# A change to a kernel

A Trainium2 kernel in raw Bass. Each change is traced through the code before it is run; then its result is given, and at the end why.

## The inputs

From the reference program:

~~~python
D_MODEL = 1024
BATCH = 1
SEQ = 512
DEPTH = 2
GRID_W = 64
CTX_LEN = 256
W_CONV = D_MODEL
W_LRU = D_MODEL
W_EVEN = W_CONV + W_LRU
N_LRU_HEADS = 8
LRU_HEAD_DIM = W_LRU // N_LRU_HEADS
CONV_WIDTH = 31
CONV_PAD = (15, 15)
SHORT_CONV_WIDTH = 4
SHORT_CONV_PAD = (2, 1)
LRU_C = 8.0
W_POOL = 2 * D_MODEL
POOL_WINDOWS = (2, 4, 8, 16)
N_POOL_GROUPS = len(POOL_WINDOWS)
POOL_GROUP_DIM = W_POOL // N_POOL_GROUPS
N_EVEN = (DEPTH + 1) // 2
N_ODD = DEPTH // 2
RMS_EPS = 1e-6
LN_EPS = 1e-5
DEPTH_2 = 1
HEAD_DIM = 64
BRANCH_W = D_MODEL // 4
N_BRANCH = 4
N_HEADS = BRANCH_W // HEAD_DIM
SC_K = 3
SB_BLOCK = 128
SSM_GROUPS = 2
SSM_STATE = 64
SSM_CONV_K = 4
SSM_CHUNK = 256
SSM_CONV_DIM = BRANCH_W + 2 * SSM_GROUPS * SSM_STATE
MOBA_BLOCK = 256
MOBA_TOPK = 3
MOBA_QCHUNK = 128
SEQ_MULTIPLE = 256
FFN_HIDDEN = ((8 * D_MODEL + 3 * 256 - 1) // (3 * 256)) * 256
W_A_IN = 3 * BRANCH_W
W_B_IN = 3 * BRANCH_W
W_C_IN = BRANCH_W + SSM_CONV_DIM + N_HEADS
W_D_IN = 3 * BRANCH_W
def setup_inputs(seed=0):
    out = dict(first_inputs(seed))
    for name, value in second_inputs(seed + 1).items():
        if name != "x":
            out[name + "_2"] = value
    return out
def setup_inputs(seed=0):
    import zlib
    import numpy as np
    out = dict(_drawn_inputs(seed))
    spreads = {}
    factors = {'ev_conv_b': 8.0,
     'ev_ln_g': 4.342,
     'ev_ln_b': 8.0,
     'ev_b_r': 8.0,
     'ev_b_i': 8.0,
     'ssm_conv_b_2': 5.173,
     'ssm_d_2': 8.0,
     'ssm_norm_g_2': 7.145,
     'norm2_g_2': 4.775,
     'final_g_2': 2.884}
    for name, (base, spread) in spreads.items():
        noise = np.random.default_rng([zlib.crc32(name.encode()), seed]).standard_normal(out[name].shape)
        drawn = base * np.exp(spread * noise) if base else spread * noise
        out[name] = __import__('jax').numpy.asarray(drawn.astype(out[name].dtype))
    for name, factor in factors.items():
        out[name] = (out[name] * factor).astype(out[name].dtype)
    return out
~~~

## The kernel

This version passes the check below. Parts that the changes do not touch are left out, as marked.

~~~python
import numpy as np
import concourse.bass as bass
from concourse import mybir
from contextlib import ExitStack
P = 128
D = 1024
T = 512
TC = 256
NT = D // P
NB = T // P
MOD_RING = 2
RING = 4
AHEAD = 3
QUARTERS = 4
KC = 8
CW = KC * P
CONV_K, SCONV_K, SSM_K, SHORT_K = 31, 4, 4, 3
# ... lines 18 to 35 left out
SCALE = HD ** -0.5
def vector_columns():
    at, cols = 0, {}
    for name, n in (
# ... lines 40 to 44 left out
        ("ssm_d", 2), ("ssm_norm_g", 2), ("norm2_g", NT), ("final_g2", NT), ("w_dt", NT * NH), ("pick", 2), ("pick4", NH),
    ):
        cols[name] = at
        at += n
    return cols, at
VC, NVEC = vector_columns()
# ... lines 51 to 59 stand in the diff
    for g in range(POOL_LEVELS):
        if g == 0:
            s += [("u", g, t) for t in range(4)] + [("g", g, t) for t in range(4)]
# ... lines 63 to 80 left out
NAMES = chunk_names()
C = {n: k for k, n in enumerate(NAMES)}
# ... lines 83 to 121 left out
    def did(self, ins):
        ins.then_inc(self.sem, 1)
        self.n += 1
        return self.n
    def wait(self, n=None):
        self.engine.wait_ge(self.sem, self.n if n is None else n)
# ... lines 128 to 145 left out
def program(nc, grep, wts, modr, modt, crep, vecs, consts, x_in, ctx_in, out):
    ctx = ExitStack()
    base0 = (nc.sbuf_base + 31) // 32 * 32
    K = 1024
# ... lines 150 to 154 left out
    X = at("X", NT * T, 48 * K)
    h_hi = at("h_hi", NT * T, 64 * K, F32R)
    h_lo = at("h_lo", NT * T, 80 * K, F32R)
# ... lines 158 to 161 left out
    cst = at("cst", 512, o_cst)
# ... lines 163 to 177 left out
    def bank(b, w=512, o=0):
        return banks[:, b * 512 + o:b * 512 + o + w]
    S = {n: ctx.enter_context(nc.semaphore("s_" + n)) for n in SEMS}
    s_raw = [ctx.enter_context(nc.semaphore(f"s_raw{s}")) for s in range(RING)]
    s_mod0 = [ctx.enter_context(nc.semaphore(f"s_mod0_{j}")) for j in range(4)]
    s_rep = [ctx.enter_context(nc.semaphore(f"s_rep{s}")) for s in range(2)]
    s_mraw = [ctx.enter_context(nc.semaphore(f"s_mraw{s}")) for s in range(MOD_RING)]
    def tile(t, f, w=T, stride=None, o=0):
        stride = w if stride is None else stride
        return t[:, f * stride + o:f * stride + o + w]
    def col(name, k=0):
        return vec[:, VC[name] + k:VC[name] + k + 1]
# ... lines 190 to 218 left out
    ctx_x = at("ctx_x", NT * TC, o_tr)
    sq = (aa[0], aa[1], at("sq2", T, o_tr - 4 * K), tg)
    csq = at("csq", NT * TC, area)
# ... lines 222 to 227 stand in the diff
    assert o_sga + 64 * K <= o_tr
    modv0 = small[:, 16:64]
    modv1 = small[:, 64:88]
    g0, g0c, g1 = small[:, 88:96], small[:, 96:104], small[:, 104:112]
# ... lines 232 to 235 left out
    eps_rms, eps_ln = small[:, 352:353], small[:, 353:354]
    eps_sq = small[:, 387:388]
    cb2, gn, nsp8 = small[:, 354:362], small[:, 362:370], small[:, 370:386]
    cs3 = cs.rearrange("p (k m) -> p k m", m=32)
    pick = cols("pick", 2)
# ... lines 241 to 247 stand in the diff
    dg, rc = rstd_b, small[:, 192:200]
    hs_pair, s_one = small[:, 388:390], small[:, 389:390]
    h_pair = small[:, 390:392]
# ... lines 251 to 286 left out
    av_hi, av_lo = p("av_hi", 16, F32R), p("av_lo", 16, F32R)
    dtv, av, acs, mx, nl = p("dtv", 16), p("av", 16), p("acs", 16), p("mx", NB), p("nl", NB)
# ... lines 289 to 292 left out
    yt = [at(f"yt{k}", T, o_2 + 2 * K * k) for k in range(2)]
# ... lines 294 to 333 left out
    def sp():
        e = nc.sync
        def replicas(i):
            e.wait_ge(S["uu"], i + 1)
            if i > 1:
                e.wait_ge(S["mm"], C["cw", i - 2] + 1)
# ... lines 340 to 344 left out
        e.wait_ge(s_mod0[QUARTERS - 1], 16)
        for c in range(RING, N_CHUNKS):
# ... lines 347 to 350 left out
            else:
                e.wait_ge(S["lo"], N_SPLIT[c - RING] + 1)
# ... lines 353 to 357 left out
    def pool():
        e = nc.gpsimd
        e.dma_start(vec[:, :], vecs).then_inc(S["vec"], 16)
        e.dma_start(cst[:, :], consts[:, 0:512]).then_inc(S["cst"], 16)
        e.wait_ge(s_mod0[QUARTERS - 1], 16)
        e.dma_start(csb[:, :], crep).then_inc(S["crep"], 16)
        e.wait_ge(S["norm_lo"], 2 * NT)
# ... lines 365 to 375 left out
    def act():
        e = nc.scalar
        own = Own(e, S["a"])
        fn = e.activation
# ... lines 380 to 386 left out
        def ahead(*name):
            hi(C[name] + AHEAD)
        def product(*name):
            e.wait_ge(S["mm"], C[name] + 1)
# ... lines 391 to 393 left out
        def root(n, dst, b, eps, d, w=T):
            e.wait_ge(S["fsum"], n - 2)
            fn(dst, bank(b, w), ACT.Sqrt, bias=eps, scale=1.0 / d).then_inc(S["f_sq"], 1)
        def token_root(n, o, src, eps):
            e.wait_ge(S["fsum"], n - 2)
            fn(rc[:, o:o + NB], src, ACT.Sqrt, bias=eps, scale=1.0 / D).then_inc(S["f_sq"], 1)
        def norm_high(q, w, hi_t, shift, tmps):
            for k in range(NT):
                e.wait_ge(S["norm_t"], NT * q + k + 1)
                if shift is None:
                    fn(tile(hi_t, k, w), tmps[k % 3][:, 0:w], ACT.Copy).then_inc(S["norm_hi"], 1)
                else:
                    fn(tile(hi_t, k, w), tmps[k % 3][:, 0:w], ACT.Identity, bias=shift(k)).then_inc(S["norm_hi"], 1)
        for j in range(2):
            e.dma_start(X[:, j * 4 * T:(j + 1) * 4 * T], x_in[:, j * 4 * T:(j + 1) * 4 * T]).then_inc(S["x1" if j else "x"], 16)
        e.dma_start(ctx_x[:, :], ctx_in).then_inc(S["ctx"], 16)
        for j in range(QUARTERS):
# ... lines 411 to 420 left out
        fn(tmp16[1], tmp16[1], ACT.Exp, scale=-1.0).then_inc(S["sp_e"], 1)
        for n in range(NT):
# ... lines 423 to 433 stand in the diff
            fn(tile(rows0, j), bank(5), ACT.Copy).then_inc(S["rows_c"], 1)
        def first_high(n):
# ... lines 436 to 445 stand in the diff
        hi(1)
        for j in range(QUARTERS):
            e.wait_ge(S["norm_t"], 4 * j + 4)
            for n in range(4 * j, 4 * j + 4):
                first_high(n)
                if n % 4 == 1 and j < QUARTERS - 1:
                    rows_copy(j + 1)
            if j < 2:
                hi(2 + j)
        e.wait_ge(S["crep"], 16)
        fn(csb[:, :], csb[:, :], ACT.Silu).then_inc(S["csb"], 1)
        def head_input(I, b):
            if I:
                e.wait_ge(S["conv"], I)
            else:
                e.wait_ge(S["pad"], 1)
            if I > NT:
                e.wait_ge(S["thr"], I)
            w = len_of(I)
            fn(xp[:, 2:2 + w], bank(b, w), ACT.Copy).then_inc(S["xp"], 1)
        def head_high(I):
            e.wait_ge(S["conv"], I + 1)
            if I > NT:
                product("gx", I - NT - 1)
            elif I == NT:
                product("gc", NT - 1)
            elif I > 1:
                product("gc", I - 2)
            fn(part(u_hi, I), part(u, I), ACT.Copy).then_inc(S["uhi"], 1)
        def head_gates(I, gates):
# ... lines 476 to 478 left out
            for k in range(2):
# ... lines 480 to 482 left out
                own.did(fn(tr[k][:, 0:w], gates[2 * k], ACT.Tanh, bias=at_c(144), scale=0.5))
                m = fn(ti[k][:, 0:w], gates[2 * k + 1], ACT.Tanh, bias=at_c(160), scale=0.5)
# ... lines 485 to 487 left out
                fn(aa[k][:, 0:w], tr[k][:, 0:w], ACT.Exp, bias=at_c(128), scale=at_c(128))
                fn(th_of(I, k), tr[k][:, 0:w], ACT.Tanh, bias=at_c(112), scale=at_c(112))
                fn(tr[k][:, 0:w], tr[k][:, 0:w], ACT.Exp, bias=at_c(370), scale=at_c(370)).then_inc(S["e2"], 1)
        def head_roots(I):
            for k in range(2):
                e.wait_ge(S["mv"], 2 * I + k + 1)
                fn(th_of(I, k), th_of(I, k), ACT.Sqrt, scale=0.25).then_inc(S["sq"], 1)
        def gate(i):
            product("vg", i)
# ... lines 497 to 516 stand in the diff
            if i < NT - 1:
                head_high(i + 1)
            head_roots(i)
        def convolved(i):
            product("cw", i)
            fn(tile(U, i, T, UW), bank(3), ACT.Identity, bias=cb2[:, i:i + 1]).then_inc(S["cpe"], 1)
        for i in range(NT):
            ahead("xb", i)
            product("xb", i)
            head_input(NT + i, 0)
            head_high(NT + i)
# ... lines 528 to 530 left out
            product("gb", i)
            if i:
                e.wait_ge(S["yblo"], i)
            fn(tg[:, :], bank(1), ACT.Tanh, scale=0.5).then_inc(S["tgt"], 1)
# ... lines 535 to 537 left out
            fn(tile(sga, i), bank(2), ACT.Tanh, scale=0.5).then_inc(S["sgat"], 1)
# ... lines 539 to 547 left out
        for k in range(NT + 1):
            if k < NT:
# ... lines 550 to 552 left out
                fn(ti[0][:, :] if k == 0 else tr[k % 2][:, :], tile(U, k, T, UW), ACT.Square).then_inc(S["usq"], 1)
# ... lines 554 to 560 left out
        for k in range(NT + 1):
# ... lines 562 to 565 left out
            if k < NT:
                e.wait_ge(S["yln"], k + 1)
                fn(s_c[k % 3], s_b[k % 3], ACT.Silu, bias=col("ln_b", k)).then_inc(S["ysil"], 1)
            if k > 0:
                e.wait_ge(S["yga"], k)
                fn(tile(h_hi, k - 1), s_b[(k - 1) % 3], ACT.Copy).then_inc(S["yhi"], 1)
        for f in range(NT):
# ... lines 573 to 579 left out
            fn(s1[:, :] if f == 0 else sqa[:, :], tile(X, f), ACT.Square).then_inc(S["xsq"], 1)
            e.wait_ge(S["norm_t"], 2 * NT + f + 1)
# ... lines 582 to 584 left out
        e.wait_ge(S["rb"], 1)
        fn(rbs1[:, :], bank(6), ACT.Copy).then_inc(S["rbs"], 1)
        for k in range(NT):
            if k == 4:
                ahead("u", 0, 1)
            e.wait_ge(S["norm_t"], 3 * NT + k + 1)
            fn(tile(h_hi, k), n_t1[k % 3], ACT.Identity, bias=modv1[:, k:k + 1]).then_inc(S["norm_hi"], 1)
        for g in range(POOL_LEVELS):
# ... lines 593 to 602 left out
            def gate(t):
                product("g", g, t)
                if g:
                    e.wait_ge(S["gylo"], 4 * (g - 1) + t + 1)
                fn(sg[t][:, :], bank(2 + t % 2), ACT.Silu).then_inc(S["gsil"], 1)
# ... lines 608 to 740 left out
        def stick():
            sp_, zz = ew[:2]
            for h in range(NH):
# ... lines 744 to 747 left out
                fn(ww[:, :], wide, ACT.Abs, scale=SCALE).then_inc(S["st_abs"], 1)
# ... lines 749 to 751 left out
                fn(ww[:, :], zz[:, :], ACT.Ln, bias=1.0).then_inc(S["st_ln"], 1)
# ... lines 753 to 769 left out
        def moba():
            pm, pT, o = ew
            e.wait_ge(S["yb_lo"], 2)
            for h in range(NH):
# ... lines 774 to 776 left out
                for b in range(NB):
                    m = fn(blk(pm, NB - 1 - b, (b + 1) * P), pblk(NB - 1 - b, (b + 1) * P), ACT.Exp, bias=mx[:, b:b + 1],
                           scale=SCALE, accum_out=nl[:, b:b + 1])
# ... lines 780 to 798 left out
        def mamba():
            gm, dk = ew[0], (ew[1], ew[2])
# ... lines 801 to 803 left out
            fn(tmp16[1], tmp16[1], ACT.Exp, scale=-1.0).then_inc(S["sp_e"], 1)
            e.wait_ge(S["dts"], 1)
            fn(av[:, :], cols("a_log", NB * NH), ACT.Exp).then_inc(S["dte"], 1)
# ... lines 807 to 809 left out
            fn(av_hi[:, :], av[:, :], ACT.Copy).then_inc(S["dte"], 1)
            yield
            for g in range(2):
# ... lines 813 to 817 left out
                for h in (2 * g, 2 * g + 1):
                    e.wait_ge(S["ma_d"], h + 1)
                    fn(dk[h % 2][:, :], dk[h % 2][:, :], ACT.Exp).then_inc(S["ma_e"], 1)
                    yield
                    if h % 2:
# ... lines 823 to 829 stand in the diff
                yield
        run(inputs_qkv(0))
        products = strand(inputs_a(), inputs_qkv(1), inputs_c(), merge(0, 0), merge(1, 1), merge(2, 3))
# ... lines 833 to 838 left out
        for f in range(NT):
# ... lines 840 to 843 left out
            fn(s1[:, :] if f == 0 else sqa[:, :], tile(X, f), ACT.Square).then_inc(S["xsq"], 1)
            e.wait_ge(S["wg"], f + 1)
            fn(tile(h_hi, f), xg[f % 2], ACT.Copy).then_inc(S["whi"], 1)
# ... lines 847 to 861 left out
        for tb in range(NB):
            for g in (2 * tb, 2 * tb + 1):
                e.wait_ge(S["res"], 3 * NT + g + 1)
                fn(fs[g % 2][:, :], tile(Xt, g), ACT.Square, accum_out=fsq[:, g:g + 1]).then_inc(S["xsq"], 1)
            e.wait_ge(S["xsum"], 2 * NT - 3 + tb + 1)
            fn(rsq[:, tb:tb + 1], fsq[:, 2 * tb:2 * tb + 1], ACT.Sqrt, bias=eps_rms, scale=1.0 / D).then_inc(S["f_sq"], 1)
    def dve():
        e = nc.vector
        own = Own(e, S["v"])
        tt, ts, stt = e.tensor_tensor, e.tensor_scalar, e.scalar_tensor_tensor
        def lo(c):
            if c >= N_CHUNKS or WHOLE[c]:
                return
            e.wait_ge(S["hi"], N_SPLIT[c] + 1)
            w = WIDTH[c]
            tt(slot(w_lo, c, 0, w), slot(raw, c, 0, w), slot(w_hi, c, 0, w).bitcast(F32), ALU.subtract).then_inc(S["lo"], 1)
        def ahead(*name):
            lo(C[name] + AHEAD)
        def product(*name):
            e.wait_ge(S["mm"], C[name] + 1)
        def low(dst, src, hi_ap):
            return tt(dst, src, hi_ap.bitcast(F32), ALU.subtract)
        def softplus16(n, src, sign):
            z, x, s, sq_, acc, t = tmp16
            if n > 1:
                ts(z, src, sign, None, ALU.mult).then_inc(S["sp_z"], 1)
# ... lines 888 to 896 left out
            own.did(ts(acc, sq_, 1.0 / 15, None, ALU.mult))
            for k in (13, 11, 9, 7, 5, 3):
                own.wait()
                own.did(stt(acc, acc, 1.0 / k, sq_, ALU.add, ALU.mult))
            own.wait()
            own.did(stt(acc, acc, 1.0, s, ALU.add, ALU.mult))
            own.wait()
            own.did(ts(z, z, 0.0, None, ALU.max))
            own.wait()
            return acc, z
        def inverse(n, dst):
            e.wait_ge(S["f_sq"], n)
            own.did(e.reciprocal(dst, dst))
            own.wait()
        def conditioning(n):
            e.wait_ge(s_mraw[n % MOD_RING], 16 * (n // MOD_RING + 1))
# ... lines 913 to 919 stand in the diff
            for j in range(NB):
                ts(dg[:, j * P:(j + 1) * P], ident, rc[:, o + j:o + j + 1], None, ALU.mult).then_inc(S["dg"], 1)
        def norm_low(q, src, w, r, gain, shift, hi_t, lo_t, tmps):
            for k in range(NT + 1):
                if k < NT:
                    if k > 2:
                        e.wait_ge(S["norm_lo"], NT * q + k - 2)
                    stt(tmps[k % 3][:, 0:w], tile(src, k, w), gain(k), r, ALU.mult, ALU.mult).then_inc(S["norm_t"], 1)
                if k > 0:
                    j = k - 1
                    e.wait_ge(S["norm_hi"], NT * q + j + 1)
                    if shift is None:
                        low(tile(lo_t, j, w), tmps[j % 3][:, 0:w], tile(hi_t, j, w)).then_inc(S["norm_lo"], 1)
                    else:
                        stt(tile(lo_t, j, w), tmps[j % 3][:, 0:w], shift(j), tile(hi_t, j, w).bitcast(F32),
                            ALU.add, ALU.subtract).then_inc(S["norm_lo"], 1)
# ... lines 936 to 946 left out
        ts(tmp16[0], cols("lam", 2 * NT), -1.0, None, ALU.mult).then_inc(S["sp_z"], 1)
        acc, z = softplus16(1, cols("lam", 2 * NT), -1.0)
        own.did(stt(sp4, acc, 2.0, z, ALU.mult, ALU.add))
        own.wait()
        own.did(ts(nsp4, sp4, -4.0, None, ALU.mult))
        own.did(ts(hb_r, cols("b_r", 2 * NT), 0.5, None, ALU.mult))
        own.did(ts(hb_i, cols("b_i", 2 * NT), 0.5, None, ALU.mult))
        own.did(ts(cb2, cols("conv_b", NT), 2.0, None, ALU.mult))
        own.did(tt(gn, cols("final_g", NT), cols("norm1_g", NT), ALU.mult))
# ... lines 956 to 971 stand in the diff
            mb = cols("mod_b", 2 * NT).rearrange("p (a k two) -> p a k two", a=2, two=1)
            src = bank(6, 4 * NT).rearrange("p (a k two) -> p a k two", a=2, two=2)
            for q in range(2):
                tt(mv0[:, 0:2, k0:k0 + 2, q:q + 1], src[:, :, k0:k0 + 2, q:q + 1], mb[:, :, k0:k0 + 2, :], ALU.add).then_inc(S["norm_t"], 1)
            e.wait_ge(S["norm_t"], 4 * j + 2)
            for q, dst in enumerate((g0, g0c)):
                stt(third(dst[:, k0:k0 + 2]), mv0[:, 1, k0:k0 + 2, q:q + 1], 1.0, third(cols("norm_g", 2, k0)),
# ... lines 979 to 985 stand in the diff
                tt(tile(ctx_x, k, TC), tile(ctx_x, k, TC), bank(3, TC), ALU.mult).then_inc(S["x_prep"], 1)
# ... lines 987 to 1006 stand in the diff
            w, uI = len_of(I), part(u, I)
            e.wait_ge(S["xp"], I + 1)
            if I > NT:
                e.wait_ge(S["yblo"], I - NT)
            own.did(ts(uI, xp[:, 0:w], sw(0), col("sconv_b", I % NT), ALU.mult, ALU.add))
            for k in range(1, SCONV_K):
                own.wait()
                m = stt(uI, xp[:, k:k + w], sw(k), uI, ALU.mult, ALU.add)
# ... lines 1015 to 1017 left out
        def head_low(I):
            e.wait_ge(S["uhi"], I + 1)
            low(part(u_lo, I), part(u, I), part(u_hi, I)).then_inc(S["ulo"], 1)
        def head_drive(I):
            w = len_of(I)
            for k in range(2):
                e.wait_ge(S["e2"], 2 * I + k + 1)
                stt(th_of(I, k), tr[k][:, 0:w], 1.0, th_of(I, k), ALU.add, ALU.mult).then_inc(S["mv"], 1)
                own.did(stt(ti[k][:, 0:w], ti[k][:, 0:w], 1.0, part(u, I), ALU.add, ALU.mult))
        def head_scan(I, init):
            w = len_of(I)
            for k in range(2):
                e.wait_ge(S["sq"], 2 * I + k + 1)
# ... lines 1031 to 1046 left out
        e.wait_ge(S["norm_lo"], 2 * NT)
        own.did(e.memset(u3[:, :, 0:HALO], 0.0))
        own.did(e.memset(u3[:, :, HALO + T:UW], 0.0))
        own.did(e.memset(ctx_state, 0.0))
        own.did(e.memset(csum[:, :], 0.0))
        for k in range(2):
# ... lines 1053 to 1059 stand in the diff
            if i == 0:
                ahead("xc", 0)
                head_conv(0)
                head_low(0)
# ... lines 1064 to 1070 stand in the diff
                head_low(i + 1)
            head_scan(i, lambda k: 0.0)
            for k in range(2):
                m = e.tensor_copy(ctx_state[:, 2 * i + k:2 * i + k + 1], tr[k][:, (TC - 1, 0)[k]:(TC, 1)[k]])
# ... lines 1075 to 1084 left out
        for i in range(NT):
# ... lines 1086 to 1092 left out
            stt(tg[:, :], tg[:, :], 1.0, bank(1), ALU.add, ALU.mult).then_inc(S["sgb"], 1)
# ... lines 1094 to 1097 left out
            stt(tile(sga, i), tile(sga, i), 1.0, bank(2), ALU.add, ALU.mult).then_inc(S["sga"], 1)
# ... lines 1099 to 1109 left out
            stt(u[:, :], u[:, :], 0.5, tg[:, :], ALU.mult, ALU.mult).then_inc(S["yact"], 1)
# ... lines 1111 to 1114 left out
            low(tile(yb_lo, i), u[:, :], tile(yb_hi, i)).then_inc(S["yblo"], 1)
# ... lines 1116 to 1121 left out
        e.wait_ge(S["fsum"], 1)
        ts(mu, bank(0), 1.0 / D, None, ALU.mult).then_inc(S["ymu"], 1)
# ... lines 1124 to 1138 left out
        for k in range(NT + 2):
# ... lines 1140 to 1143 left out
            if k < NT:
                if k > 2:
                    e.wait_ge(S["yalo"], k - 2)
                stt(s_b[k % 3], tile(U, k, T, UW), col("ln_g", k), rs, ALU.mult, ALU.mult).then_inc(S["yln"], 1)
            if 0 < k <= NT:
                e.wait_ge(S["ysil"], k)
                stt(s_b[(k - 1) % 3], s_c[(k - 1) % 3], 0.5, tile(sga, k - 1), ALU.mult, ALU.mult).then_inc(S["yga"], 1)
            if k > 1:
                e.wait_ge(S["yhi"], k - 1)
                low(tile(h_lo, k - 2), s_b[(k - 2) % 3], tile(h_hi, k - 2)).then_inc(S["yalo"], 1)
        def plain_low(k):
            e.wait_ge(S["norm_hi"], 2 * NT + k + 1)
            low(tile(p_lo, k), gxt[k % 3][:, :], tile(p_hi, k)).then_inc(S["norm_lo"], 1)
        for f in range(NT):
# ... lines 1158 to 1160 left out
            stt(tile(X, f), bank(BANK_OF[f]), modv0[:, 32 + 2 * f:33 + 2 * f], tile(X, f), ALU.mult, ALU.add).then_inc(S["res"], 1)
            if f > 2:
                e.wait_ge(S["norm_lo"], 2 * NT + f - 2)
            e.wait_ge(S["res"], f + 1)
            ts(gxt[f % 3][:, :], tile(X, f), g1[:, f:f + 1], None, ALU.mult).then_inc(S["norm_t"], 1)
# ... lines 1166 to 1180 left out
            stt(tile(h_lo, k), n_t1[k % 3], modv1[:, k:k + 1], tile(h_hi, k).bitcast(F32), ALU.add, ALU.subtract).then_inc(S["norm_lo"], 1)
# ... lines 1182 to 1190 left out
                stt(n_t1[k % 3], tile(X, k), g1[:, k:k + 1], rbs1[:, :], ALU.mult, ALU.mult).then_inc(S["norm_t"], 1)
# ... lines 1192 to 1260 left out
            low(tile(e_lo, k), gxt[k % 3][:, :], tile(e_hi, k)).then_inc(S["norm_lo"], 1)
# ... lines 1262 to 1269 left out
            ts(gxt[f % 3][:, :], tile(X, f), gn[:, f:f + 1], None, ALU.mult).then_inc(S["norm_t"], 1)
# ... lines 1271 to 1296 left out
            stt(n_t2[k % 3], tile(X, k), gn[:, k:k + 1], rbs, ALU.mult, ALU.mult).then_inc(S["norm_t"], 1)
        def hybrid_low(k):
            e.wait_ge(S["norm_hi"], 5 * NT + k + 1)
            low(tile(h_lo, k), n_t2[k % 3], tile(h_hi, k)).then_inc(S["norm_lo"], 1)
# ... lines 1301 to 1303 left out
        def inputs_a():
            for t in range(2):
# ... lines 1306 to 1312 left out
                for k in range(SHORT_K):
                    if k:
                        own.wait()
                    src, wk = cpad[t][:, 1 + k:1 + k + T], col("conv_a_w", t * SHORT_K + k)
# ... lines 1317 to 1324 left out
                low(tile(y_lo, t), ct[t][:, :], tile(y_hi, t)).then_inc(S["ya_lo"], 1)
                yield
        def inputs_c():
# ... lines 1328 to 1330 left out
            for t in range(4):
# ... lines 1332 to 1335 left out
                for k in range(SSM_K):
                    src, wk = cpad[t % 2][:, k:k + T], col("ssm_conv_w", t * SSM_K + k)
# ... lines 1338 to 1347 left out
        def merge(n, br):
            for half in range(2):
# ... lines 1350 to 1354 left out
                for j in range(6):
# ... lines 1356 to 1367 left out
                    if n == 3 and j > 1:
                        f = 4 * half + j - 2
                        e.wait_ge(S["mhi"], f + 1)
                        low(tile(m_lo, f), tile(M, f), tile(m_hi, f)).then_inc(S["mlo"], 1)
                yield
        def stick():
            sp_, zz = ew[:2]
            for h in range(NH):
# ... lines 1376 to 1394 left out
                low(sp_lo[:, :], sp_[:, :], sp_hi[h % 2][:, :]).then_inc(S["st_sp"], 1)
# ... lines 1396 to 1404 left out
                if h % 2:
                    t = h // 2
                    e.wait_ge(S["yb_hi"], t + 1)
                    low(tile(y_lo, 2 + t), sp_[:, 0:T], tile(y_hi, 2 + t)).then_inc(S["yb_lo"], 1)
                yield
        def moba():
            pm, pT, o = ew
            for h in range(NH):
                e.wait_ge(S["mo_qk"], h + 1)
                for b in range(NB):
                    dg = pblk(NB - 1 - b, P, b * P)
                    own.did(tt(dg, dg, neg, ALU.add))
                    own.wait()
# ... lines 1418 to 1423 stand in the diff
                for b in range(NB):
# ... lines 1425 to 1431 stand in the diff
                    t = h // 2
                    e.wait_ge(S["yd_hi"], t + 1)
                    low(tile(y_lo, 6 + t), tile(o, t), tile(y_hi, 6 + t)).then_inc(S["yd_lo"], 1)
                yield
        def mamba():
            gm, dk = ew[0], (ew[1], ew[2])
            def decays(h):
                for dst, src in ((abc_hi, av_hi), (abc_lo, av_lo)):
                    m = e.tensor_copy(dst[:, :].rearrange("p (n c) -> p n c", c=P),
                                      src[:, :].rearrange("p (n h) -> p n h", h=NH)[:, :, h:h + 1].to_broadcast([P, NB, P]))
                m.then_inc(S["ma_abc"], 1)
            e.wait_ge(S["dtm"], 2)
            own.did(tt(av[:, :], bank(2, 16), cols("dt_bias", NB * NH), ALU.add))
            own.wait()
            acc, z = softplus16(2, av[:, :], 1.0)
            stt(dtv[:, :], acc, 2.0, z, ALU.mult, ALU.add).then_inc(S["dts"], 1)
            e.wait_ge(S["dts"], 1)
            e.wait_ge(S["dte"], 1)
            stt(av[:, :], av[:, :], -1.0, dtv[:, :], ALU.mult, ALU.mult).then_inc(S["dta"], 1)
            yield
            e.wait_ge(S["ma_cs"], 1)
            own.did(e.tensor_copy(acs[:, :], bank(OUT, 16)))
# ... lines 1454 to 1459 stand in the diff
                for n in range(NB):
                    m = tt(blk(gm, n, P), blk(gm, n, P), tri, ALU.mult)
                m.then_inc(S["ma_tri"], 1)
# ... lines 1463 to 1473 stand in the diff
                        m = ts(blk(d_, n), bank(h % 2, T - P * n, P * n), acs[:, n * NH + h:n * NH + h + 1], 0.0, ALU.subtract, ALU.min)
                    m.then_inc(S["ma_d"], 1)
                    if h < NH - 1:
                        decays(h + 1)
# ... lines 1478 to 1481 left out
                    if h % 2:
                        e.wait_ge(S["ma_pv"], g + 1)
                        own.did(stt(yt[g][:, :], tile(bc, g), col("ssm_d", g), bank(OUT), ALU.mult, ALU.add))
# ... lines 1485 to 1493 stand in the diff
                yield
        ahead("qk", 0, 0)
# ... lines 1496 to 1507 left out
        token_scales(6, NB)
# ... lines 1509 to 1513 left out
        e.wait_ge(S["rb"], 3)
# ... lines 1515 to 1528 left out
        for f in range(NT):
            ahead("wo", f)
            product("wo", f)
            tt(tile(X, f), bank(f % 4), tile(X, f), ALU.add).then_inc(S["res"], 1)
            e.wait_ge(S["res"], 2 * NT + f + 1)
            ts(xg[f % 2], tile(X, f), col("norm2_g", f), None, ALU.mult).then_inc(S["wg"], 1)
# ... lines 1535 to 1540 left out
            low(tile(h_lo, f), xg[f % 2], tile(h_hi, f)).then_inc(S["wlo"], 1)
        inverse(9, rstd_b[:, :])
        for f in range(FFN_TILES):
# ... lines 1544 to 1555 left out
            low(tile(f_lo, f), t, tile(f_hi, f)).then_inc(S["flo"], 1)
# ... lines 1557 to 1559 left out
        for tb in range(NB):
# ... lines 1561 to 1568 left out
            for g in (2 * tb, 2 * tb + 1):
                stt(tile(Xt, g), tile(Xt, g), rsq[:, tb:tb + 1], tile(gb, g % 2), ALU.mult, ALU.mult).then_inc(S["fin"], 1)
    def pe():
        e = nc.tensor
        mm = e.matmul
        def ready(*name):
            e.wait_ge(S["lo"], N_SPLIT[C[name]] + 1)
            return C[name]
        def three(o, c, b, r_hi, r_lo, start, stop):
            wh, wl = slot(w_hi, c, b * P, P), slot(w_lo, c, b * P, P)
            mm(o, wh, r_hi, start=start, stop=False)
            mm(o, wh, r_lo, start=False, stop=False)
            return mm(o, wl, r_hi, start=False, stop=stop)
        def blocks(o, c, hi_t, lo_t, b0=0, k0=0, n=KC, w=T, start=True, stop=True, sem=None, base=0):
            for k in range(n):
                if sem is not None:
                    e.wait_ge(sem, base + k + 1)
                last = three(o, c, b0 + k, tile(hi_t, k0 + k, w), tile(lo_t, k0 + k, w), start and k == 0, stop and k == n - 1)
            return last
        def feature_sum(b, total, w=T):
            mm(bank(b, w), ones, total, start=True, stop=True).then_inc(S["fsum"], 1)
        def token_sum(b, total, w, start, stop, nb=NB):
            n = w.shape[1]
            for j in range(nb):
# ... lines 1593 to 1599 stand in the diff
            last.then_inc(S["rb"], 1)
        def mod_rows(j):
            e.wait_ge(s_mod0[j], 16)
            for k in range(KC):
# ... lines 1604 to 1607 left out
        def mod_columns(j):
            e.wait_ge(S["rows_c"], j + 1)
            for b in range(4):
                last = mm(bank(6, 2, 2 * (b // 2 * NT + 2 * j + b % 2)), rows0[:, j * T + b * P:j * T + (b + 1) * P], pick,
                          start=True, stop=True)
# ... lines 1613 to 1645 stand in the diff
                if k == 0:
                    ready("xc", i)
                last = three(bank((4, 7)[i], TC), C["xc", i], k, tile(hc_hi, k, TC), tile(hc_lo, k, TC), k == 0, k == KC - 1)
            if k == KC - 1:
# ... lines 1650 to 1675 stand in the diff
                blocks(bank(0), c, h_hi, h_lo).then_inc(S["mm"], 1)
            if 0 < i < NT - 1:
# ... lines 1678 to 1686 stand in the diff
            if i:
                e.wait_ge(S["gread"], i)
            for b in range(4):
                last = three(bank(5 + b // 2, TC, TC * (b % 2)), c, b, part(u_hi, i), part(u_lo, i), True, True)
            last.then_inc(S["mm"], 1)
        e.wait_ge(S["uu"], NT)
        for i in range(NT):
            c = ready("xb", i)
            e.wait_ge(S["xp"], NT + i)
            blocks(bank(0), c, h_hi, h_lo).then_inc(S["mm"], 1)
            c = ready("gb", i)
            if i:
                e.wait_ge(S["sgb"], i)
            blocks(bank(1), c, h_hi, h_lo).then_inc(S["mm"], 1)
            c = ready("ga", i)
            if i:
                e.wait_ge(S["sga"], i)
            blocks(bank(2), c, h_hi, h_lo).then_inc(S["mm"], 1)
# ... lines 1705 to 1736 left out
        for f in range(3, NT):
# ... lines 1738 to 1741 left out
            if f == 7:
                e.wait_ge(S["f_sq"], 3)
# ... lines 1744 to 1752 left out
        for f in range(3, NT):
            c = ready("ya", f)
            if f < NT - 1:
                blocks(bank(BANK_OF[f]), c, h_hi, h_lo, start=False).then_inc(S["mm"], 1)
            else:
# ... lines 1758 to 1760 left out
                blocks(bank(BANK_OF[f]), c, h_hi, h_lo, b0=5, k0=5, n=3, start=False).then_inc(S["mm"], 1)
        for g in range(POOL_LEVELS):
            def pooled(j):
# ... lines 1764 to 1766 left out
                blocks(bank(j % 2), c, h_hi, h_lo).then_inc(S["mm"], 1)
            def gate(t):
                c = ready("g", g, t)
                if 4 * g + t > 1:
                    e.wait_ge(S["gsil"], 4 * g + t - 1)
                blocks(bank(2 + t % 2), c, h_hi, h_lo).then_inc(S["mm"], 1)
# ... lines 1773 to 1971 left out
        def mamba():
            gm, dk = ew[0], (ew[1], ew[2])
# ... lines 1974 to 1991 left out
            for g in range(2):
# ... lines 1993 to 1996 left out
                else:
                    e.wait_ge(S["ma_y"], 1)
# ... lines 1999 to 2002 left out
                for h in (2 * g, 2 * g + 1):
# ... lines 2004 to 2011 left out
                    if h % 2:
                        e.wait_ge(S["ma_dk"], h + 1)
                        if g:
                            e.wait_ge(S["yc_lo"], 1)
# ... lines 2016 to 2023 stand in the diff
        products = strand(inputs_a(), inputs_qkv(1), inputs_c(), merge(0, 0), merge(1, 1), merge(2, 3))
        alternate(stick(), products, STICK_STEPS)
# ... lines 2026 to 2029 left out
        for f in range(NT):
            c = ready("wo", f)
            if f > 3:
                e.wait_ge(S["res"], 2 * NT + f - 3)
            blocks(bank(f % 4), c, m_hi, m_lo, sem=S["mlo"] if f == 0 else None).then_inc(S["mm"], 1)
        def turned(g):
            if g > 2:
                e.wait_ge(S["xtc"], g - 2)
            for j in range(4):
                last = e.transpose(bank(1 + g % 3, P, j * P), X[:, (4 * (g % 2) + j) * T + g // 2 * P:(4 * (g % 2) + j) * T + (g // 2 + 1) * P], ident)
            last.then_inc(S["xt"], 1)
        for f in range(FFN_TILES):
# ... lines 2042 to 2045 left out
            blocks(bank(b), c, h_hi, h_lo, sem=S["wlo"] if f == 0 else None).then_inc(S["mm"], 1)
# ... lines 2047 to 2050 left out
            blocks(bank(b + 1), c, h_hi, h_lo).then_inc(S["mm"], 1)
# ... lines 2052 to 2061 left out
        for k in range(last_rows):
            ready("fd", k)
            e.wait_ge(S["flo"], k + 1)
            if k == 0:
                e.wait_ge(S["xtc"], 2 * NB)
                e.wait_ge(S["f_sq"], 9)
# ... lines 2068 to 2210 left out
~~~

## The check

Each version is built for the chip and then run in the instruction-level simulator with its race detector on. The run must end, and the outputs must be finite and agree with the reference within bounds. A version can fail by a data race, a semaphore race, a deadlock, NaN or inf, wrong values, a read of memory that it has not written, or a refusal by the build. The simulator fills memory that was never written with NaN and refuses most reads of bytes that still belong to an earlier tile.

## Change 1, to the kernel above

~~~diff
--- before.py
+++ after.py
@@ -51,9 +51,9 @@
 CC = {"ident": 0, "ones": 128, "inv_cnt": 256, "tri_ones": 512, "after": 1024, "past": 1152, "neg": 1280}
 NCONST = 1408
 def chunk_names():
-    s = [("vg", 0)]
-    for i in range(NT):
-        s += [("va", i)] + [("xc", 0)] * (i == 0) + [("xc", i + 1), ("vg", i + 1)] * (i < NT - 1) + [("gc", i)]
+    s = [("vg", 0), ("va", 0), ("xc", 0), ("xc", 1), ("vg", 1), ("gc", 0)]
+    for i in range(1, NT):
+        s += [("vg", i)] * (i > 1) + [("va", i)] + [("xc", i + 1)] * (i < NT - 1) + [("gc", i)]
     for i in range(NT):
         s += [("xb", i), ("gb", i), ("ga", i), ("gx", i), ("cw", i)]
     s += [("yb", f) for f in range(NT)] + [("ya", f) for f in range(NT)]
@@ -222,6 +222,10 @@
     xn = at("xn", NT * T, 80 * K)
     xdg = at("xdg", 6 * P, area + 16 * K)
     rc0 = small[:, 288:294]
+    def square_of(k):
+        return sq[k and 1 + (k - 1) % 3][:, :]
+    def own_shift(n):
+        return n // 4 == QUARTERS - 1 and first[n][0] == 1
     cs = csum[:, 0:32 * NT]
     rows0 = at("rows0", 4 * T, area + 8 * K)
     n_t = [at(f"n_t{k}", T, area + 2 * K * k) for k in range(3)]
@@ -241,7 +245,10 @@
     mv0 = modv0.rearrange("p (a k two) -> p a k two", a=3, two=2)
     first = [(q, k) for j in range(QUARTERS) for q in (1, 0) for k in (2 * j, 2 * j + 1)]
     place = {qk: n for n, qk in enumerate(first)}
-    N_DIAG = NT + 6
+    prep = [("add", 1, k) for k in range(1, NT)] + [("add", 0, k) for k in range(1, 6)] + [("diag", j) for j in range(NB)]
+    prep += [("add", 0, k) for k in (6, 7)] + [("times", 1, 0), ("times", 1, 1)] + [("diag", NB), ("diag", NB + 1)]
+    prep += [("times", q, k) for q, k in first[2:]]
+    PREP = {name: n + 1 for n, name in enumerate(prep)}
     u3 = U[:, :].rearrange("p (f w) -> p f w", w=UW)
     s1, s2, sqa, sqb = (at(f"s_{n}", T, limit // 32 * 32 - 2 * K * (n + 1)) for n in range(4))
     rstd_b = at("rstd_b", T, limit // 32 * 32 - 2 * K * 5)
@@ -423,11 +430,14 @@
             if n % 4 == 0:
                 e.wait_ge(S["x1" if n else "x"], 16)
             if n > 3:
-                e.wait_ge(S["x_sum"], n - 3)
-            fn(sq[n % 4][:, :], tile(X, n), ACT.Square).then_inc(S["x_sq"], 1)
-        e.wait_ge(S["x_sum"], NT)
+                e.wait_ge(S["x_prep"], PREP["add", 1, n - 3])
+            fn(square_of(n), tile(X, n), ACT.Square).then_inc(S["x_sq"], 1)
+        e.wait_ge(S["ctx"], 16)
+        for n in range(NT):
+            fn(tile(csq, n, TC), tile(ctx_x, n, TC), ACT.Square).then_inc(S["x_sq"], 1)
+        e.wait_ge(S["x_sum"], 1)
         fn(rc0[:, 0:NB], bank(0, NB), ACT.Sqrt, bias=eps_rms, scale=1.0 / D).then_inc(S["f_sq"], 1)
-        e.wait_ge(S["x_sum"], 2 * NT)
+        e.wait_ge(S["x_sum"], 3)
         fn(rc0[:, NB:NB + 2], bank(1, 2), ACT.Sqrt, bias=eps_rms, scale=1.0 / D).then_inc(S["f_sq"], 1)
         def rows_copy(j):
             e.wait_ge(S["rows"], j + 1)
@@ -436,10 +446,11 @@
             q, k = first[n]
             src, w, hi_t, gain = ((ctx_x, TC, hc_hi, g0c), (xn, T, h_hi, g0))[q]
             shift = modv0[:, 2 * k + 1 - q:2 * k + 2 - q]
-            e.wait_ge(S["x_prep"], N_DIAG + n + 1)
+            e.wait_ge(S["x_prep"], PREP["times", q, k])
             if n > 2:
                 e.wait_ge(S["norm_lo"], n - 2)
-            fn(n_t[n % 3][:, 0:w], tile(src, k, w), ACT.Identity, bias=shift, scale=gain[:, k:k + 1])
+            if not own_shift(n):
+                fn(n_t[n % 3][:, 0:w], tile(src, k, w), ACT.Identity, bias=shift, scale=gain[:, k:k + 1])
             fn(tile(hi_t, k, w), tile(src, k, w), ACT.Identity, bias=shift, scale=gain[:, k:k + 1]).then_inc(S["norm_hi"], 1)
         hi(0)
         rows_copy(0)
@@ -497,20 +508,25 @@
             if i:
                 e.wait_ge(S["uu"], i)
             fn(tg[:, :], bank(1), ACT.Tanh, scale=0.5).then_inc(S["sig"], 1)
+        ahead("va", 0)
         gate(0)
+        ahead("xc", 0)
+        product("xc", 0)
+        head_input(0, 4)
+        head_high(0)
         for i in range(NT):
-            ahead("va", i)
-            if i == 0:
-                ahead("xc", 0)
-                product("xc", 0)
-                head_input(0, 4)
-                head_high(0)
+            if i > 1:
+                ahead("vg", i)
+                gate(i)
+            if i:
+                ahead("va", i)
             if i < NT - 1:
                 ahead("xc", i + 1)
                 product("xc", i + 1)
                 head_input(i + 1, (4, 7)[(i + 1) % 2])
-                ahead("vg", i + 1)
-                gate(i + 1)
+            if i == 0:
+                ahead("vg", 1)
+                gate(1)
             ahead("gc", i)
             product("gc", i)
             head_gates(i, [bank(5, TC), bank(5, TC, TC), bank(6, TC), bank(6, TC, TC)])
@@ -823,7 +839,8 @@
                         e.wait_ge(S["ma_yt"], g + 1)
                         fn(dk[0][:, 0:T], yt[g][:, :], ACT.Square).then_inc(S["ma_sq"], 1)
                     yield
-                root(8 + g, dk[1][:, 0:T], 2, eps_rms, P)
+                e.wait_ge(S["fsum"], 6 + g)
+                fn(rc[:, 0:NB], bank(2, NB), ACT.Sqrt, bias=eps_rms, scale=1.0 / P).then_inc(S["f_sq"], 1)
                 yield
                 e.wait_ge(S["ma_y"], g + 1)
                 fn(tile(y_hi, 4 + g), yt[g][:, :], ACT.Copy).then_inc(S["yc_hi"], 1)
@@ -913,7 +930,7 @@
             if n == 0:
                 e.wait_ge(S["csb"], 1)
             e.tensor_tensor_reduce(mod_slot(n), mod_slot(n), csb[:, :], 1.0, 0.0, ALU.mult, ALU.add, modcol[:, n:n + 1]).then_inc(S["mdv"], 1)
-        def token_scales(n, o):
+        def token_scales(n, o, dg=dg):
             e.wait_ge(S["f_sq"], n)
             own.did(e.reciprocal(rc[:, o:o + NB], rc[:, o:o + NB]))
             own.wait()
@@ -956,16 +973,26 @@
         own.wait()
         own.did(ts(sp4, sp4, 4.0, None, ALU.mult))
         own.did(ts(nsp8, nsp4, 2.0, None, ALU.mult))
-        e.wait_ge(S["ctx"], 16)
-        for k in range(NT):
-            tt(tile(csq, k, TC), tile(ctx_x, k, TC), tile(ctx_x, k, TC), ALU.mult).then_inc(S["x_prep"], 1)
-        e.wait_ge(S["cst"], 16)
-        for n, o, w in ((1, 0, NB), (2, NB, 2)):
+        def square_sum(q, k):
+            e.wait_ge(S["x_sq"], NT * (1 - q) + k + 1)
+            a, b = (square_of(0), square_of(k)) if q else (tile(csq, 0, TC), tile(csq, k, TC))
+            if k > 1:
+                e.wait_ge(S["x_prep"], PREP["add", q, k - 1])
+            tt(a, a, b, ALU.add).then_inc(S["x_prep"], 1)
+        def diagonals(n, o, w):
             e.wait_ge(S["f_sq"], n)
             own.did(e.reciprocal(rc0[:, o:o + w], rc0[:, o:o + w]))
             own.wait()
             for j in range(o, o + w):
                 ts(tile(xdg, j, P), ident, rc0[:, j:j + 1], None, ALU.mult).then_inc(S["x_prep"], 1)
+        for k in range(1, NT):
+            square_sum(1, k)
+        for k in range(1, 6):
+            square_sum(0, k)
+        e.wait_ge(S["cst"], 16)
+        diagonals(1, 0, NB)
+        for k in (6, 7):
+            square_sum(0, k)
         def first_gains(j):
             e.wait_ge(S["cols"], j + 1)
             k0 = 2 * j
@@ -979,7 +1006,7 @@
                     ALU.add, ALU.mult).then_inc(S["norm_t"], 1)
         def first_tile(n):
             q, k = first[n]
-            e.wait_ge(S["x_sum"], 2 * NT + 2 - q)
+            e.wait_ge(S["x_sum"], 2 if q else 4)
             if q:
                 tt(tile(xn, k), tile(X, k), bank(2), ALU.mult).then_inc(S["x_prep"], 1)
             else:
@@ -987,20 +1014,28 @@
         def first_low(n):
             q, k = first[n]
             w, hi_t, lo_t = ((TC, hc_hi, hc_lo), (T, h_hi, h_lo))[q]
+            if own_shift(n):
+                e.wait_ge(S["norm_lo"], n - 2)
+                own.did(ts(n_t[n % 3][:, :], tile(xn, k), g0[:, k:k + 1], modv0[:, 2 * k:2 * k + 1], ALU.mult, ALU.add))
+                own.wait()
             e.wait_ge(S["norm_hi"], n + 1)
             low(tile(lo_t, k, w), n_t[n % 3][:, 0:w], tile(hi_t, k, w)).then_inc(S["norm_lo"], 1)
-        for n in range(8):
-            first_tile(n)
+        first_tile(0)
+        first_tile(1)
+        diagonals(2, NB, 2)
+        first_tile(2)
+        first_tile(3)
         for j in range(QUARTERS):
             first_gains(j)
             for n in range(4 * j, 4 * j + 4):
                 first_low(n)
                 if j == 0 and n < 2:
                     lo(n)
-                if 0 < j < 3 and n % 4 == 3:
-                    lo(j + 1)
-                if j < 2:
-                    first_tile(8 + n)
+                if j == 1 and n % 4 > 1:
+                    lo(n % 4)
+                if j < 3:
+                    first_tile(4 + n)
+        ahead("va", 0)
         def head_conv(I):
             def sw(k):
                 return col("sconv_w", I % NT * SCONV_K + k)
@@ -1053,7 +1088,10 @@
             own.did(e.memset(rep[k][96:128, :].rearrange("p (j w) -> p j w", w=RW)[:, :, T + 6:T + 7], 0.0))
         own.wait()
         for i in range(NT):
-            ahead("va", i)
+            if i > 1:
+                ahead("vg", i)
+            if i:
+                ahead("va", i)
             e.wait_ge(S["sig"], i + 1)
             product("va", i)
             stt(tile(U, i, T, UW, UW + HALO), tg[:, :], 1.0, bank(0), ALU.add, ALU.mult).then_inc(S["uu"], 1)
@@ -1064,7 +1102,8 @@
             if i < NT - 1:
                 ahead("xc", i + 1)
                 head_conv(i + 1)
-                ahead("vg", i + 1)
+            if i == 0:
+                ahead("vg", 1)
             ahead("gc", i)
             head_drive(i)
             if i < NT - 1:
@@ -1418,6 +1457,7 @@
                     own.did(e.reduce_max(mx[:, b:b + 1], pblk(NB - 1 - b, (b + 1) * P), AX.X))
                 own.wait()
                 ts(mx[:, :], mx[:, :], -SCALE, None, ALU.mult).then_inc(S["mo_mx"], 1)
+                yield
                 e.wait_ge(S["mo_p"], h + 1)
                 own.did(e.reciprocal(nl[:, :], nl[:, :]))
                 own.wait()
@@ -1425,7 +1465,6 @@
                     n = (NB - 1 - b, (b + 1) * P)
                     m = ts(blk(pm, *n), blk(pm, *n), nl[:, b:b + 1], None, ALU.mult)
                 m.then_inc(S["mo_n"], 1)
-                yield
                 yield
                 yield
                 if h % 2:
@@ -1454,6 +1493,10 @@
             e.wait_ge(S["ma_xt"], 1)
             tt(xd[:, :].rearrange("p (n d) -> p n d", d=HD), banks[:, 0:2 * 512].rearrange("p (n d) -> p n d", d=HD),
                third(dtv[:, :]).to_broadcast([P, 16, HD]), ALU.mult).then_inc(S["ma_xd"], 1)
+            e.wait_ge(S["dte"], 2)
+            own.did(low(av_lo[:, :], av[:, :], av_hi[:, :]))
+            own.wait()
+            decays(0)
             yield
             for g in range(2):
                 e.wait_ge(S["ma_gc"], g + 1)
@@ -1463,11 +1506,6 @@
                 yield
                 for h in (2 * g, 2 * g + 1):
                     d_ = dk[h % 2]
-                    if h == 0:
-                        e.wait_ge(S["dte"], 2)
-                        own.did(low(av_lo[:, :], av[:, :], av_hi[:, :]))
-                        own.wait()
-                        decays(0)
                     e.wait_ge(S["ma_row"], h + 1)
                     own.wait()
                     for n in range(NB):
@@ -1485,9 +1523,10 @@
                         own.wait()
                         tt(yt[g][:, :], yt[g][:, :], tile(zs, g), ALU.mult).then_inc(S["ma_yt"], 1)
                     yield
-                inverse(7 + g, dk[1][:, 0:T])
-                stt(yt[g][:, :], yt[g][:, :], col("ssm_norm_g", g), dk[1][:, 0:T], ALU.mult, ALU.mult).then_inc(S["ma_y"], 1)
-                yield
+                token_scales(7 + g, 0, dk[1])
+                yield
+                e.wait_ge(S["rb"], 4 + g)
+                stt(yt[g][:, :], yt[g][:, :], col("ssm_norm_g", g), bank(2), ALU.mult, ALU.mult).then_inc(S["ma_y"], 1)
                 e.wait_ge(S["ma_y"], g + 1)
                 e.wait_ge(S["yc_hi"], g + 1)
                 low(tile(y_lo, 4 + g), yt[g][:, :], tile(y_hi, 4 + g)).then_inc(S["yc_lo"], 1)
@@ -1593,7 +1632,7 @@
                 last = mm(bank(b, n, n * j), total[:, j * P:(j + 1) * P], w,
                           start=start and j == 0, stop=stop and j == nb - 1)
             return last
-        def spread(b, n):
+        def spread(b, n, dg=dg):
             for j in range(NB):
                 e.wait_ge(S["dg"], NB * n + j + 1)
                 last = mm(bank(b, P, j * P), ones, dg[:, j * P:(j + 1) * P], start=True, stop=True)
@@ -1613,33 +1652,30 @@
             last.then_inc(S["cols"], 1)
         def first_spread(b, o, n):
             for j in range(n):
-                e.wait_ge(S["x_prep"], NT + o + j + 1)
+                e.wait_ge(S["x_prep"], PREP["diag", o + j])
                 last = mm(bank(b, P, j * P), ones, tile(xdg, o + j, P), start=True, stop=True)
             last.then_inc(S["x_sum"], 1)
         e.wait_ge(S["cst"], 16)
         e.wait_ge(S["eps"], 1)
-        for k in range(NT):
-            e.wait_ge(S["x_sq"], k + 1)
-            token_sum(0, sq[k % 4][:, :], s_one, k == 0, k == NT - 1).then_inc(S["x_sum"], 1)
-        for k in range(NT):
-            e.wait_ge(S["x_prep"], k + 1)
-            token_sum(1, tile(csq, k, TC), s_one, k == 0, k == NT - 1, 2).then_inc(S["x_sum"], 1)
-        first_spread(2, 0, NB)
-        first_spread(3, NB, 2)
+        e.wait_ge(S["x_prep"], PREP["add", 1, NT - 1])
+        token_sum(0, square_of(0), s_one, True, True).then_inc(S["x_sum"], 1)
         e.wait_ge(S["sil"], 1)
         mod_rows(0)
+        first_spread(2, 0, NB)
+        e.wait_ge(S["x_prep"], PREP["add", 0, NT - 1])
+        token_sum(1, tile(csq, 0, TC), s_one, True, True, 2).then_inc(S["x_sum"], 1)
         mod_columns(0)
+        first_spread(3, NB, 2)
         mod_rows(1)
-        def first_gate(k):
+        mod_columns(1)
+        def first_gate(k, names=("vg", "va")):
             e.wait_ge(S["norm_lo"], place[1, k] + 1)
-            if k == 0:
-                ready("vg", 0)
-                ready("va", 0)
-            g = three(bank(1), C["vg", 0], k, tile(h_hi, k), tile(h_lo, k), k == 0, k == KC - 1)
-            v = three(bank(0), C["va", 0], k, tile(h_hi, k), tile(h_lo, k), k == 0, k == KC - 1)
-            if k == KC - 1:
-                g.then_inc(S["mm"], 1)
-                v.then_inc(S["mm"], 1)
+            for name in names:
+                if k == 0:
+                    ready(name, 0)
+                last = three(bank((0, 1)[name == "vg"]), C[name, 0], k, tile(h_hi, k), tile(h_lo, k), k == 0, k == KC - 1)
+                if k == KC - 1:
+                    last.then_inc(S["mm"], 1)
         def first_context(i, j):
             for k in (2 * j, 2 * j + 1):
                 e.wait_ge(S["norm_lo"], place[0, k] + 1)
@@ -1650,26 +1686,30 @@
                 last.then_inc(S["mm"], 1)
         first_gate(0)
         first_gate(1)
-        mod_columns(1)
+        first_gate(2)
         mod_rows(2)
-        first_gate(2)
+        first_gate(3)
         mod_columns(2)
-        first_gate(3)
         first_context(0, 0)
         first_context(0, 1)
         mod_rows(3)
+        first_context(1, 0)
+        first_context(1, 1)
         first_gate(4)
         mod_columns(3)
         first_gate(5)
-        for j in range(2):
-            first_context(1, j)
-        for i in range(2):
-            first_context(i, 2)
-        first_gate(6)
-        first_gate(7)
-        for i in range(2):
-            first_context(i, 3)
+        first_context(0, 2)
+        first_context(1, 2)
+        for name in ("vg", "va"):
+            first_gate(6, (name,))
+            first_gate(7, (name,))
+        first_context(0, 3)
+        first_context(1, 3)
         for i in range(NT):
+            if i > 1:
+                c = ready("vg", i)
+                e.wait_ge(S["sig"], i)
+                blocks(bank(1), c, h_hi, h_lo).then_inc(S["mm"], 1)
             if i:
                 c = ready("va", i)
                 e.wait_ge(S["uu"], i)
@@ -1678,9 +1718,9 @@
                 c = ready("xc", i + 1)
                 e.wait_ge(S["xp"], i)
                 blocks(bank((4, 7)[(i + 1) % 2], TC), c, hc_hi, hc_lo, w=TC).then_inc(S["mm"], 1)
-            if i < NT - 1:
-                c = ready("vg", i + 1)
-                e.wait_ge(S["sig"], i + 1)
+            if i == 0:
+                c = ready("vg", 1)
+                e.wait_ge(S["sig"], 1)
                 blocks(bank(1), c, h_hi, h_lo).then_inc(S["mm"], 1)
             c = ready("gc", i)
             e.wait_ge(S["ulo"], i + 1)
@@ -2016,8 +2056,9 @@
                         weighted_values(g, xd, lambda n: blk(dk[0], n), lambda n: blk(dk[1], n)).then_inc(S["ma_pv"], 1)
                     yield
                 e.wait_ge(S["ma_sq"], g + 1)
-                feature_sum(2, dk[0][:, 0:T])
-                yield
+                token_sum(2, dk[0][:, 0:T], s_one, True, True).then_inc(S["fsum"], 1)
+                yield
+                spread(2, 3 + g, dk[1])
                 yield
         run(inputs_qkv(0))
         e.wait_ge(S["xfin"], 1)
~~~

### Trace

1. The hunks, in the order of the diff.
 - `chunk_names`: moves `vg i` to the start of trip i for i > 1.
 - `square_of`, `own_shift`; `prep`/`PREP` replaces `N_DIAG` (semaphore x_prep).
 - ACT: squares of X into sq, squares of ctx_x into csq, roots into rc0 on x_sum 1 and 3; `first_high` skips the n_t write for own_shift tiles; gate loop reordered; mamba root goes to rc[:, 0:4] from bank 2.
 - DVE: `token_scales` gains a `dg` argument; `square_sum`, `diagonals`; `first_low` computes n_t itself for own_shift tiles; `lo` calls and `first_tile` rescheduled; one moba yield moved; `decays(0)` moved earlier; mamba uses `token_scales` and bank 2.
 - PE: `spread` gains `dg`; one token sum per source; first gates and contexts reordered; `vg` moved; mamba token sum and spread(2, 3+g).

2. Chunk order. The names run vg0 0, va0 1, xc0 2, xc1 3, vg1 4, gc0 5, va1 6, xc2 7, gc1 8, vg2 9. PE issues vg0, va0, xc0, xc1 from the first_* helpers, then vg1, gc0, va1, xc2, gc1, vg2, va2, and at the last trip vg7, va7, gc7. ACT `ahead` gives chunks 4, 5, 6, 7, 8, 9, 10, 11, 12, and DVE the same. vg2 waits sig 2, which gate(1) gives after reading bank 1; gate(2) waits uu 2. This closes.

3. x_prep count. DVE issues 7 adds for X, adds 1..5 for ctx, four diagonals, adds 6 and 7, times(1,0), times(1,1), two diagonals, then 14 times. That is `prep` item by item, 36 in all. DVE is the only incrementer.

4. Do the squares overwrite one another? k = 1, 2, 3 take sq[1], sq[2], sq[3], and k = 4 takes sq[1] after `PREP["add", 1, 1]`. For k > 1 each add waits for the add before it. csq tiles 0 and 1 share bytes with n_t[0], both at `area`. PE reads csq tile 0 for x_sum 3, after add (0,7), and ACT waits x_sum 3 before its first n_t write. DVE no longer waits ctx, but its x_sq waits of 10 to 16 follow ACT's `e.wait_ge(S["ctx"], 16)`. This closes.

5. x_sum and early deadlock. PE increments in the order token_sum(0) 1, spread(2) 2, token_sum(1) 3, spread(3) 4. ACT waits 1 and 3, DVE waits 2 for q = 1 and 4 for q = 0. `diagonals(2, NB, 2)` waits f_sq 2, which needs x_sum 3, and PE issues that before `mod_columns(0)`. mod_columns(1) needs rows_c 2, given after first_high(1), which has no norm_lo wait and needs only times(1,1) and norm_t 4. No cycle.

6. The PE quarter order. first_gate(2) needs norm_lo 5 and first_gate(3) needs 6, both before rows_copy(3). first_context(1,0) needs lo(3): DVE calls it at n = 7, after ACT's hi(3), whose preceding rows_copy(2) only needs mod_rows(2), issued earlier. mod_rows(3) precedes it, so rows_copy(3) at n = 9 can be met. mm increments come as vg0, va0, xc0, xc1. Banks 1, 0, 4 and 7 hold separate accumulations. This closes.

7. own_shift. QUARTERS - 1 = 3, so n = 12 and 13, with first[12] = (1,6) and first[13] = (1,7). The new DVE instruction is `ts(n_t[n % 3][:, :], tile(xn, k), g0[:, k:k + 1], modv0[:, 2 * k:2 * k + 1], ALU.mult, ALU.add)`. Its two [P,1] scalars are fp32, so the operands are legal.
 - n_t[0] was last read by first_low(9), covered by norm_lo 10; ACT's next write, at n = 15, waits norm_lo 13. Safe.
 - xn tile 6 was written by first_tile(12), at n = 8. Later DVE work in `first_gains(3)` has been waited for at norm_t 14, after that write on the same FIFO engine. Safe.
 - modv0 columns of quarter 3 come from the two `tt`, norm_t 13 and 14, also covered by that wait.

8. Who writes g0[:, 6:7]? `first_gains(3)` ends with two `stt` into g0 and g0c, norm_t 15 and 16, and the next printed line after `ALU.add, ALU.mult).then_inc(S["norm_t"], 1)` is `def first_tile(n):`. The loop then enters first_low(12). Is there any wait for norm_t 15 before the `ts`? The only one is `e.wait_ge(S["norm_lo"], n - 2)`, that is 10, while norm_lo already stands at 12 from instructions issued before first_gains(3). The `own.wait()` comes after the `ts`, and `e.wait_ge(S["norm_hi"], n + 1)`, which follows ACT's norm_t 16 wait, now also comes after it.

9. Does engine order close it? The Trainium skill's VectorE page says the drain does not make a same-engine read-after-write safe, and names a [P,1] value used as the next scalar operand as one read stale. It adds that one intervening DVE op removed the effect on hardware; here the g0c `stt` intervenes, so the chip might read the right value. That is a timing observation and no semaphore order. This kernel waits on its own increments for such reads: `e.wait_ge(S["norm_t"], 4 * j + 2)` inside first_gains, and `e.wait_ge(S["res"], f + 1)`. A race detector has no edge from the g0 write to this read. In the old version the gain was read only by ACT, behind norm_t.

10. n = 13. g0[:, 7:8] is read after first_low(12) waited norm_hi 13, which ACT gave after norm_t 16. Ordered; only n = 12 is bare.

11. Mamba tail. fsum waits 6 + g match the old root's n - 2. f_sq 7 and 8 are unchanged, so inverse(9) still fits. dg counts 12 + j + 1 and 16 + j + 1, and rb 4 and 5, follow the earlier `e.wait_ge(S["rb"], 3)`. dk[1] was released by ma_pv. Bank 2 is read by ACT before f_sq, then written by spread after dg, then read by DVE before ma_y, which PE waits for at g = 1. The default `dg=dg` is the outer rstd_b.

12. The moba yield and `decays(0)` keep the yield counts. The matching PE lines are left out, so the interleaving there is not settled either way.

13. Weighing. Counts, banks and deadlock waits close. The one open access is the DVE read of g0[:, 6:7] in first_low(12) after the g0 `stt` with no wait on norm_t. It is on every schedule and comes early, before the gate loop. The forecast is a data race on g0; the doubt is whether the detector accepts order on one engine with an instruction between.

Verdict before the run: it fails with a data race (chance of passing: 27 in 100).

### Result

The version failed with a data race.

~~~text
RaceCondition: Single-core race (core 0)
READ(small_56) without proper synchronization with prior op WRITE(small_56) which is DVE instruction #99, but this READ is only synchronized with DVE instructions through #98.
Prior Instruction I-3366 : DVE TensorScalarPtr wait:S[s_norm_t]>=14 out=[dt.float32@small_56_set+94:[[392, 128], [1, 2]]] in=[dt.float32@small_56_set+44:[[392, 128], [2, 2]], 1, dt.float32@vec_55_set+22:[[340, 128], [1, 2]]] op0=AluOpType.add reverse0=False op1=AluOpType.mult reverse1=False apply_transpose=False is_tensor_scalar_addr=False is_scalar_tensor_tensor=True is_tensor_tensor_scan=False negate_second_output=False  update:S[s_norm_t]++1
Current Instruction I-3369 : DVE TensorScalarPtr wait:S[s_norm_lo]>=10 out=[dt.float32@n_t0_90_set:[[512, 128], [1, 512]]] in=[dt.float32@xn_87_set+3072:[[4096, 128], [1, 512]], dt.float32@small_56_set+94:[[392, 128], [1, 1]], dt.float32@small_56_set+28:[[392, 128], [1, 1]]] op0=AluOpType.mult reverse0=False op1=AluOpType.add reverse1=False apply_transpose=False is_tensor_scalar_addr=False is_scalar_tensor_tensor=False is_tensor_tensor_scan=False negate_second_output=False  update:S[s_v]++1
~~~

## Trying a fix

Step 8 found it. DVE #99 (I-3366, update `norm_t`) writes `small` +94, which is `g0[:, 6:7]`; I-3369, the new `ts` at n = 12, reads it, synchronized only through #98. A repair can supply a `norm_t` wait before that `ts`.

~~~diff
--- before.py
+++ after.py
@@ -1016,4 +1016,5 @@
             w, hi_t, lo_t = ((TC, hc_hi, hc_lo), (T, h_hi, h_lo))[q]
             if own_shift(n):
+                e.wait_ge(S["norm_t"], 4 * (n // 4) + 4)
                 e.wait_ge(S["norm_lo"], n - 2)
                 own.did(ts(n_t[n % 3][:, :], tile(xn, k), g0[:, k:k + 1], modv0[:, 2 * k:2 * k + 1], ALU.mult, ALU.add))
~~~

For n = 12 and 13 the wait is for 16, the count after both `stt` of `first_gains(3)`, so the g0 columns are complete before either `ts`. DVE itself issued those increments earlier and they need only PE's columns and norm_t 14, so no cycle arises; no count changes. The remaining risk is a later fault that the early stop hid, chiefly in the mamba and moba interleaving, whose partner lines are partly left out. Chance of passing: 73 in 100.

The patched version passed the check.

The run confirms that the wait for 16 orders both gain writes before the `ts`, and the check found no further fault; the patched version was not run on a chip. It cures the fault and keeps all of change 1. A wait for 15 would cover `g0`; 16 also waits for the `g0c` write. At n = 13 the wait adds nothing, since step 10's order already holds.

## Why change 1 failed

A DVE read of a value that DVE itself wrote needs a wait or an explicit drain that orders it after the write: a wait can be on the writer's own increment, or on an increment that is itself ordered after it, as `norm_hi` 13 is at n = 13. The check enforces this, and the kernel waits on the writer's own increments elsewhere. Before the change, ACT's `e.wait_ge(S["norm_t"], 4 * j + 4)` protected the gain. On a chip it is unclear (not run): the Trainium skill's VectorE page says one intervening op removed the stale read, which is a measurement and no guarantee.

The trace in hindsight. Steps 8 and 9 decided it, and their counts hold. Step 10's claim that n = 13 is ordered also holds, through norm_hi 13 behind ACT's norm_t 16.

The closing doubt, whether an instruction in between on the same engine satisfies the detector, is settled: it does not.

Step 12 left the mamba and moba interleaving open because PE lines are left out. The patched version passed with that interleaving unchanged, so the check found no fault there.

To carry over. When a change lets DVE read a value that it writes itself and that formerly only another engine read behind a semaphore, check that the new reader waits on the writer's increment or on one ordered after it, or follows an explicit drain; queue order on DVE does not give that order.
